# A change to a kernel

A Trainium2 kernel in raw Bass. Each change is traced through the code before it is run; then its result is given, and at the end why.

## The inputs

From the reference program:

~~~python
D_MODEL = 1024
BATCH = 1
SEQ = 512
DEPTH = 1
CHUNK = 64
N_META = 16
SB_HEADS = 4
SB_HEAD_DIM = 64
SB_WIDTH = SB_HEADS * SB_HEAD_DIM
SSM_WIDTH = D_MODEL // 2
SSM_GROUP = 16
SSM_GROUPS = SSM_WIDTH // SSM_GROUP
SSM_STATE = 64
FFN_DIM = ((8 * D_MODEL // 3 + 127) // 128) * 128
CONV_WIDTH = 3
Q_BLOCK = 128
N_BRANCH = 2
IN_WIDTH = 3 * SB_WIDTH + SSM_WIDTH + N_BRANCH * D_MODEL
RMS_EPS = 1e-6
DT_MIN = 1e-3
DT_MAX = 1e-1
A_RE_MAX = -1e-4
kernel_name = "hybrid_stickbreak_s5_convffn"
_drawn_inputs = setup_inputs
def setup_inputs(seed: int = 0) -> dict:
    key = jax.random.key(seed)
    ks = jax.random.split(key, 24)
    f32 = jnp.float32
    nrm = lambda k, shape, s: (jax.random.normal(k, shape, f32) * s).astype(f32)
    n_idx = jnp.arange(SSM_STATE, dtype=f32)
    log_step = jax.random.uniform(ks[8], (DEPTH, SSM_GROUPS), f32,
                                  math.log(DT_MIN), math.log(DT_MAX))
    return {
        "x": nrm(ks[0], (BATCH, SEQ, D_MODEL), 1.0),
        "meta_tokens": nrm(ks[1], (N_META, D_MODEL), 1.0),
        "norm1_g": 1.0 + nrm(ks[2], (DEPTH, D_MODEL), 0.01),
        "w_in": nrm(ks[3], (DEPTH, D_MODEL, IN_WIDTH), D_MODEL ** -0.5),
        "q_norm_g": 1.0 + nrm(ks[4], (DEPTH, SB_HEAD_DIM), 0.01),
        "k_norm_g": 1.0 + nrm(ks[5], (DEPTH, SB_HEAD_DIM), 0.01),
        "ssm_a_re": -0.5 * (1.0 + nrm(ks[6], (DEPTH, SSM_GROUPS, SSM_STATE), 0.01)),
        "ssm_a_im": math.pi * n_idx + nrm(ks[7], (DEPTH, SSM_GROUPS, SSM_STATE), 0.01),
        "ssm_log_step": log_step,
        "ssm_b_re": nrm(ks[9], (DEPTH, SSM_GROUPS, SSM_STATE, SSM_GROUP), (2 * SSM_GROUP) ** -0.5),
        "ssm_b_im": nrm(ks[10], (DEPTH, SSM_GROUPS, SSM_STATE, SSM_GROUP), (2 * SSM_GROUP) ** -0.5),
        "ssm_c_re": nrm(ks[11], (DEPTH, SSM_GROUPS, SSM_GROUP, SSM_STATE), (2 * SSM_STATE) ** -0.5),
        "ssm_c_im": nrm(ks[12], (DEPTH, SSM_GROUPS, SSM_GROUP, SSM_STATE), (2 * SSM_STATE) ** -0.5),
        "ssm_d": nrm(ks[13], (DEPTH, SSM_GROUPS, SSM_GROUP), 1.0),
        "w_glu": nrm(ks[14], (DEPTH, SSM_WIDTH, SSM_WIDTH), SSM_WIDTH ** -0.5),
        "b_glu": nrm(ks[15], (DEPTH, SSM_WIDTH), 0.01),
        "w_attn_proj": nrm(ks[16], (DEPTH, SB_WIDTH, D_MODEL), SB_WIDTH ** -0.5),
        "w_ssm_proj": nrm(ks[17], (DEPTH, SSM_WIDTH, D_MODEL), SSM_WIDTH ** -0.5),
        "w_o": nrm(ks[18], (DEPTH, D_MODEL, D_MODEL), D_MODEL ** -0.5),
        "norm2_g": 1.0 + nrm(ks[19], (DEPTH, D_MODEL), 0.01),
        "w_up": nrm(ks[20], (DEPTH, D_MODEL, 2 * FFN_DIM), D_MODEL ** -0.5),
        "conv_w": nrm(ks[21], (DEPTH, CONV_WIDTH, 2 * FFN_DIM), CONV_WIDTH ** -0.5),
        "conv_b": nrm(ks[22], (DEPTH, 2 * FFN_DIM), 0.01),
        "w_down": nrm(ks[23], (DEPTH, FFN_DIM, D_MODEL), FFN_DIM ** -0.5),
    }
def setup_inputs(seed=0):
    import zlib
    import numpy as np
    out = dict(_drawn_inputs(seed))
    spreads = {}
    factors = {'norm1_g': 8.0,
     'q_norm_g': 8.0,
     'k_norm_g': 8.0,
     'ssm_a_re': 64.0,
     'ssm_a_im': 40.408,
     'ssm_log_step': 40.328,
     'ssm_b_re': 57.776,
     'ssm_b_im': 57.92,
     'ssm_c_re': 57.32,
     'ssm_c_im': 57.576,
     'b_glu': 58.151,
     'norm2_g': 31.598,
     'conv_b': 32.596}
    for name, (base, spread) in spreads.items():
        noise = np.random.default_rng([zlib.crc32(name.encode()), seed]).standard_normal(out[name].shape)
        drawn = base * np.exp(spread * noise) if base else spread * noise
        out[name] = __import__('jax').numpy.asarray(drawn.astype(out[name].dtype))
    for name, factor in factors.items():
        out[name] = (out[name] * factor).astype(out[name].dtype)
    return out
~~~

## The kernel

This version passes the check below. Parts that the changes do not touch are left out, as marked.

~~~python
from contextlib import ExitStack
import concourse.bass as bass
from concourse import mybir
F32 = mybir.dt.float32
F32R = mybir.dt.float32r
BF16 = mybir.dt.bfloat16
ALU = mybir.AluOpType
ACT = mybir.ActivationFunctionType
P = 128
D = 1024
SEQ = 512
META = 16
L = META + SEQ
LATE0 = 12
LL = L - LATE0
HL, HLL = L // 2, LL // 2
KD = D // P
# ... lines 18 to 20 left out
GROUPS, GH, ST = 32, 16, 64
KS = SW // P
PAIRS = GROUPS // 2
# ... lines 24 to 26 left out
TT_ROWS = 88
NTT = L // TT_ROWS
T8 = 8
NC = L // T8
# ... lines 31 to 45 left out
(S_STEP, S_MAG, S_SIN, S_SINH, S_COS, S_TH, S_LST, S_LRE, S_N, S_FR, S_FI, S_D2, S_D4, S_DEN, S_NR,
 S_T1, S_T2) = range(17)
U_SSM, U_K, U_V, U_Q, U_GATE, U_GLU, U_PROJ, U_WO, U_UP, U_DOWN, U_END = \
    0, 4, 6, 8, 10, 26, 28, 36, 44, 88, 104
KEY0 = (0, 128, 256, 384, 400)
REGIONS = ((0, 0, 0, 12, 256), (0, 244, 1, 128, 256),
           (1, 0, 0, 256, 528), (2, 0, 1, 256, 528),
           (3, 0, 2, 256, 528), (3, 272, 3, 384, 528), (3, 416, 4, 512, 528))
BANK_COLS = (372, 272, 272, 432)
BANK_OFF = (0, 372, 644, 916)
# ... lines 56 to 63 stand in the diff
         13: [("state", 2)], 14: [("prep", 3)], 15: [("readout", 2)],
         16: [("state", 3)], 17: [("readout", 3)],
         18: [("scores", 0)], 19: [("suffix", 0)], 20: [("values", 0), ("scores", 1)],
         21: [("suffix", 1)], 22: [("values", 1), ("scores", 2), ("gelu", 0)],
         23: [("suffix", 2), ("gelu", 1)], 24: [("values", 2), ("scores", 3)],
         25: [("suffix", 3)], 26: [("values", 3)]}
MOVES = {2: [("u_write", 0)], 3: [("u_write", 1)], 4: [("u_write", 2), ("u_read", 0)],
# ... lines 71 to 73 left out
ROW_ARE, ROW_AIM, ROW_STEP, ROW_SKIP = 0, 32, 64, 96
COL_CW, COL_CB, COL_N2, COL_BG, COL_QG, COL_KG, NCOLS = 0, 132, 176, 184, 188, 189, 190
# ... lines 76 to 81 left out
def bank_cols(b):
    return slice(BANK_OFF[b], BANK_OFF[b] + BANK_COLS[b])
def shared_queries(region, other):
    return max(region[3], other[3]), min(region[4], other[4])
def hybrid_trunk(nc, x, meta_tokens, norm1_g, w_in, q_norm_g, k_norm_g, ssm_a_re, ssm_a_im,
# ... lines 87 to 91 left out
    with ctx:
# ... lines 93 to 96 left out
        def sem(name):
            return ctx.enter_context(nc.semaphore(name))
        ps = ctx.enter_context(nc.psum_tensor("ps", [P, 8, 512], F32))
# ... lines 100 to 102 left out
        xh = sb("xh", [P, KD, L], F32R)
        xl = sb("xl", [P, KD, L], F32R)
        hT = sb("hT", [P, KD, L])
        ident = sb("ident", [P, P])
        ones = sb("ones", [P, P])
        cols = sb("cols", [P, NCOLS])
# ... lines 109 to 160 left out
        skip_i = alloc(early, "skip_i", [GH, GROUPS, GH])
        colc = alloc(early, "colc", [P, P])
# ... lines 163 to 176 left out
        aw = alloc(under, "aw", [P, ATT_COLS])
# ... lines 178 to 224 left out
        xt_copied = sem("xt_copied")
        xh_set = sem("xh_set")
# ... lines 227 to 259 left out
        ss_ps = sem("ss_ps")
        ss_v = sem("ss_v")
        rs_a = sem("rs_a")
        normed = sem("normed")
        qz_zero = sem("qz_zero")
        kh_set = sem("kh_set")
        kl_set = sem("kl_set")
# ... lines 267 to 272 stand in the diff
        soft_lo = sem("soft_lo")
        suf_ps = sem("suf_ps")
        prob_set = sem("prob_set")
        prob_hi = sem("prob_hi")
        prob_lo = sem("prob_lo")
        av_ps = sem("av_ps")
        ath_set = sem("ath_set")
# ... lines 280 to 295 left out
        zh_set = sem("zh_set")
# ... lines 297 to 313 left out
        act_link = sem("act_link")
        dve_link = sem("dve_link")
        pool_link = sem("pool_link")
        def psum2(bank, width, part=slice(0, P)):
# ... lines 318 to 344 left out
        def move_taps(eng, r):
# ... lines 346 to 349 left out
            for j in range(T8):
                p0 = GH * (T8 - 1 - j)
                eng.dma_start(toep[p0:p0 + GH, :, GH * j:P],
                              kern[:, :, 0:P - GH * j]).then_inc(kern_out[r], 16)
        block = ctx.enter_context(nc.Block())
        @block.sync
        def _(sp):
# ... lines 357 to 368 left out
            def source(unit):
# ... lines 370 to 379 left out
                if unit < U_PROJ:
                    c0 = 2 * P * (unit - U_GLU)
                    return halved(w_glu[0].rearrange("(k p) c -> p k c", p=P)[:, :, c0:c0 + 2 * P])
                if unit < U_WO:
                    c0 = P * (unit - U_PROJ)
                    return [w[0].rearrange("(k p) c -> p k c", p=P)[:, :, c0:c0 + P]
                            for w in (w_attn_proj, w_ssm_proj)]
                c0 = P * (unit - U_WO)
# ... lines 388 to 420 left out
            def u_read(r):
# ... lines 422 to 425 left out
                for j in range(T8):
                    p0 = GH * (T8 - 1 - j)
                    sp.dma_start(uc[p0:p0 + GH, r % 2], src[j]).then_inc(u_in[r], 16)
            def toep_move(r):
                move_taps(sp, r)
            def y_write(r):
                sp.wait_ge(yg_set, r + 1)
                dst = y_dram[r * P:(r + 1) * P].rearrange("(g h) j c -> j h g c", h=GH)
                for j in range(T8):
                    sp.dma_start(dst[j], yg[GH * j:GH * (j + 1)]).then_inc(y_out[r], 16)
# ... lines 436 to 448 left out
            with sp.Fori(0, KF) as f:
                for part in range(2):
                    sp.wait_ge(lo_ready, f * 2 + (U_UP - 1 + part))
# ... lines 452 to 471 left out
        def _(pool):
# ... lines 473 to 492 left out
            for k in range(KD):
                pool.wait_ge(xt_copied, k + 1)
                if k >= 2:
                    pool.wait_ge(x_acc, k - 1)
                pool.tensor_tensor(kT[:, k % 2], hT[:, k], hT[:, k], ALU.mult).then_inc(x_sq, 1)
# ... lines 498 to 596 left out
            for m in range(KD):
# ... lines 598 to 600 left out
                else:
                    pool.wait_ge(h_acc, m)
                    pool.tensor_tensor(acc[:], acc[:], sqh[m % 2][:], ALU.add).then_inc(h_acc, 1)
# ... lines 604 to 612 left out
        def _(act):
            link = linker(act, act_link)
            def split(unit, slot, n):
                act.wait_ge(raw_in[slot], (unit - slot) * 16 + 32)
                if not isinstance(unit, int) or unit >= 2:
                    act.wait_ge(unit_done, unit - 1)
                act.activation(hi[slot][:, 0:n * P], raw[slot][:, 0:n * P], ACT.Copy)\
                    .then_inc(hi_ready, 1)
# ... lines 621 to 636 left out
            for k in range(KD):
                act.wait_ge(xt_ps, k + 1)
                act.activation(halves(hT[:, k], HL), psum2(4 + 2 * (k % 2), HL), ACT.Copy)\
                    .then_inc(xt_copied, 1)
                act.activation(halves(xh[:, k], HL), psum2(4 + 2 * (k % 2), HL), ACT.Copy,
                               scale=g1[:, k:k + 1]).then_inc(xh_set, 1)
# ... lines 643 to 651 left out
            def spread(_):
                act.wait_ge(rb_v, 1)
                link(act.activation(rb[:], kT[:, 0], ACT.Ln))
                act.activation(rb[:], rb[:], ACT.Exp, scale=-0.5).then_inc(rb_a, 1)
            def norm(i):
                is_k, t, _ = norm_of(i)
                w = L if is_k else LL
                act.wait_ge(ss_v, i + 1)
                link(act.activation(ta[:, 0:w], tb[:, 0:w], ACT.Ln))
                act.activation(ta[:, 0:w], ta[:, 0:w], ACT.Exp, scale=-0.5).then_inc(rs_a, 1)
            def prep(r):
                act.wait_ge(g_t, r + 1)
                for c in range(2):
                    ins = act.activation(win[:, c], ps[:, 4 + c, :], ACT.Copy)
                ins.then_inc(win_set, 1)
            def turn_v(t):
                act.wait_ge(v_t, t + 1)
                c0 = P * t
                act.activation(vh[:, 0:4, c0:c0 + P],
                               ps[:, 4, :].rearrange("p (k c) -> p k c", c=P), ACT.Copy)
                act.activation(vh[:, 4, c0:c0 + P], ps[:, 5, 0:P], ACT.Copy).then_inc(vh_set, 1)
# ... lines 673 to 685 left out
            def head_k(t):
                act.wait_ge(normed, 4)
                if t:
                    act.wait_ge(z_ps, 2 * t)
                act.activation(kh[:], kT[:, t], ACT.Copy).then_inc(kh_set, 1)
            def head_q(h):
                if h >= 2:
                    act.wait_ge(z_ps, h - 1)
                part = slice(DH * (h % 2), DH * (h % 2) + DH)
                act.activation(qzh[h % 2][part, :], qT[part, h // 2, 0:LL], ACT.Copy)\
                    .then_inc(qh_set, 1)
            def scores(h):
# ... lines 698 to 707 stand in the diff
                if h:
                    act.wait_ge(av_ps, h)
                for b in range(AB):
                    act.wait_ge(soft_set, AB * h + b + 1)
                    act.activation(awh[:, bank_cols(b)], aw[:, bank_cols(b)], ACT.Copy)\
                        .then_inc(soft_hi, 1)
            def suffix(h):
# ... lines 715 to 719 left out
                act.wait_ge(soft_lo, AB * h + AB)
                for b in range(AB):
                    act.activation(aw[:, bank_cols(b)], ps[:, 4 + b, 0:BANK_COLS[b]], ACT.Exp)\
                        .then_inc(prob_set, 1)
                for b in range(AB):
                    act.wait_ge(prob_set, AB * h + b + 1)
                    act.activation(awh[:, bank_cols(b)], aw[:, bank_cols(b)], ACT.Copy)\
                        .then_inc(prob_hi, 1)
            def values(h):
                act.wait_ge(av_ps, h + 1)
                part = slice(DH * (h % 2), DH * (h % 2) + DH)
                act.activation(atth[part, h // 2, 0:Q_SPLIT - LATE0],
                               ps[part, 4, 0:Q_SPLIT - LATE0], ACT.Copy)
                act.activation(atth[part, h // 2, Q_SPLIT - LATE0:LL], ps[part, 5, 0:L - Q_SPLIT],
                               ACT.Copy).then_inc(ath_set, 1)
            def gelu(i):
                if i == 0:
                    act.wait_ge(y_in, 16)
                for r in (2 * i, 2 * i + 1):
                    act.activation(gh[:, r].rearrange("p (c j) -> p c j", j=T8),
                                   yT[:, r].rearrange("p j c -> p c j"), ACT.Copy)\
                        .then_inc(gh_set, 1)
            steps = {"spread": spread, "norm": norm, "prep": prep, "readout": readout,
                     "scores": scores,
                     "suffix": suffix, "values": values, "gelu": gelu, "turn_v": turn_v}
            def evacuate(unit):
                if U_K <= unit < U_V or U_Q <= unit < U_GATE:
                    i = unit - U_K if unit < U_V else unit - U_Q + 2
                    is_k, t, _ = norm_of(i)
                    dst, w = (kT, L) if is_k else (qT, LL)
# ... lines 750 to 754 left out
                if unit >= U_GLU:
# ... lines 756 to 758 left out
                    for mm in range(2):
# ... lines 760 to 762 left out
                        act.activation(halves(gt[mm][:], HL), psum2(2 * mm, HL), ACT.Sigmoid,
                                       bias=cols[:, COL_BG + m:COL_BG + m + 1])\
                           .then_inc(glu_sig, 1)
                    act.wait_ge(av_ps, HEADS)
                    for mm in range(2):
                        m = 2 * (unit - U_GLU) + mm
                        act.wait_ge(glu_val, m + 1)
                        act.activation(sh[:, m], gt[mm][:], ACT.Copy).then_inc(sh_set, 1)
# ... lines 771 to 778 left out
            for unit in range(U_PROJ):
                split(unit + 2, unit % 2, tiles_of(unit + 2))
                evacuate(unit)
                for name, i in STEPS.get(unit, []):
                    if name in steps:
                        steps[name](i)
            def mixed_hi(m):
                act.wait_ge(m_sum, m + 1)
                act.activation(mh[:, m], ma[m % 2][:], ACT.Copy).then_inc(mh_set, 1)
            open_gates(0)
            open_gates(1)
            for m in range(KD):
                unit = U_PROJ + m
                split(unit + 2, unit % 2, tiles_of(unit + 2))
                if m + 2 < KD:
                    open_gates(m + 2)
                if m:
                    mixed_hi(m - 1)
# ... lines 797 to 809 stand in the diff
            act.activation(rb[:, 0:LL], rb[:, 0:LL], ACT.Exp, scale=-0.5).then_inc(r2_a, 1)
            act.preload_act_table_set("silu_and_others")
            def cast_product(f, s):
                act.wait_ge(act_p, f + 1)
                act.activation(ah[:, bass.ds(f, 1), :].rearrange("p a c -> p (a c)"), cv[s][:, 1],
                               ACT.Copy).then_inc(ah_set, 1)
            def up(f, s, tiles=KD):
                for part in range(2):
                    split(f * 2 + (U_UP + 2 + part), part, tiles)
# ... lines 819 to 822 left out
                    act.activation(cv[s][:, part], ut[s][:, part, 2:2 + SEQ], ACT.Identity,
                                   bias=cols[:, bass.ds(m + COL_CB, 1)],
                                   scale=cols[:, bass.ds(m + COL_CW, 1)]).then_inc(cv_a, 1)
# ... lines 826 to 838 left out
            def turned(m, s, stored):
# ... lines 840 to 842 left out
                act.activation(yt[s][:], ps[:, 4 + s, :].rearrange("p (t c) -> p t c", c=P),
                               ACT.Copy).then_inc(yt_set, 1)
            def down(m, stored, s):
                for half in range(2):
                    split(m * 2 + (U_DOWN + 2 + half), half, UT)
                turned(m - 1, s, stored)
            for half in range(2):
                split(U_DOWN + 2 + half, half, UT)
# ... lines 851 to 858 left out
        def _(dve):
            link = linker(dve, dve_link)
            def split(unit, slot, n):
                dve.wait_ge(hi_ready, unit + 1)
                dve.tensor_tensor(lo[slot][:, 0:n * P], raw[slot][:, 0:n * P],
                                  hi[slot][:, 0:n * P].bitcast(F32), ALU.subtract)\
                   .then_inc(lo_ready, 1)
# ... lines 866 to 872 left out
            dve.tensor_copy(stack[sr, 0, :].rearrange("r (g p) -> r g p", g=2),
                            lst[sr].unsqueeze(2).broadcast_to([PAIRS, 2, ST]))\
# ... lines 875 to 877 left out
            link(dve.tensor_copy(colc[:], ps[:, 0, 0:P]))
            def x_lo(k):
                dve.wait_ge(xh_set, k + 1)
                dve.scalar_tensor_tensor(xl[:, k], hT[:, k], g1[:, k:k + 1],
                                         xh[:, k].bitcast(F32), ALU.mult, ALU.subtract)\
                   .then_inc(x_ready, 1)
            def add_square(k):
# ... lines 885 to 887 left out
                else:
                    dve.wait_ge(x_acc, k)
                    dve.tensor_tensor(qT[:, 0], qT[:, 0], kT[:, k % 2], ALU.add)\
                       .then_inc(x_acc, 1)
            def s(i):
                return sm[:, i, :]
            def tt(o, a, b, op):
                link(dve.tensor_tensor(s(o), s(a), s(b), op))
            are = colc[:, ROW_ARE:ROW_ARE + PAIRS]
            aim = colc[:, ROW_AIM:ROW_AIM + PAIRS]
            dve.tensor_scalar(s(S_LRE), are, A_RE_MAX, None, ALU.min).then_inc(small_v, 1)
            dve.wait_ge(small_v, 1)
            dve.wait_ge(small_a, 1)
            link(dve.tensor_tensor(s(S_LST), s(S_LRE), s(S_STEP), ALU.mult))
            link(dve.tensor_tensor(s(S_TH), aim, s(S_STEP), ALU.mult))
            link(dve.tensor_scalar(s(S_N), s(S_TH), 1.0 / TWO_PI, ROUND_MAGIC, ALU.mult, ALU.add))
            link(dve.tensor_scalar(s(S_N), s(S_N), ROUND_MAGIC, None, ALU.subtract))
            for c in (CW1, CW2, CW3):
                link(dve.scalar_tensor_tensor(s(S_TH), s(S_N), -c, s(S_TH), ALU.mult, ALU.add))
            dve.tensor_scalar(s(S_TH), s(S_TH), PI_BELOW, -PI_BELOW, ALU.min, ALU.max)\
               .then_inc(small_v, 1)
            split(0, 0, KD)
            dve.wait_ge(g1_set, 1)
            for k in range(KD):
                x_lo(k)
                if k:
                    add_square(k - 1)
# ... lines 915 to 929 stand in the diff
                dve.wait_ge(masks_set, 2)
                link(dve.tensor_tensor(pw[:, 0, 1, :], s(S_MAG), s(S_COS), ALU.mult))
                link(dve.tensor_tensor(pw[:, 1, 1, :], s(S_MAG), s(S_SIN), ALU.mult))
                link(dve.tensor_scalar(s(S_NR), pw[:, 0, 1, :], 1.0, None, ALU.subtract))
                tt(S_T1, S_NR, S_LRE, ALU.mult)
                link(dve.tensor_tensor(s(S_T2), pw[:, 1, 1, :], aim, ALU.mult))
                tt(S_FR, S_T1, S_T2, ALU.add)
                link(dve.tensor_tensor(s(S_T1), pw[:, 1, 1, :], s(S_LRE), ALU.mult))
                link(dve.tensor_tensor(s(S_T2), s(S_NR), aim, ALU.mult))
                tt(S_FI, S_T1, S_T2, ALU.subtract)
                tt(S_FR, S_FR, S_DEN, ALU.mult)
                link(dve.tensor_tensor(s(S_FI), s(S_FI), s(S_DEN), ALU.mult))
                tt(S_D2, S_MAG, S_MAG, ALU.mult)
                tt(S_D4, S_D2, S_D2, ALU.mult)
                dve.tensor_tensor(s(S_D2), s(S_D4), s(S_D4), ALU.mult).then_inc(small_v, 1)
                dve.wait_ge(small_v, 3)
            def powers(_):
                for n in (1, 2, 4):
                    at = [pw[:, c, n:n + 1, :].broadcast_to([P, n, PAIRS]) for c in range(2)]
# ... lines 949 to 953 left out
            def b_factor(_):
                dve.wait_ge(bc_in, 16 * BC_DMAS)
                f = [sm[:, c, :].unsqueeze(2).broadcast_to([P, PAIRS, GH]) for c in (S_FR, S_FI)]
                t = uc[:, 1].rearrange("p g c -> p (g c)")[:, 0:PAIRS * GH]
                cmul(dve, link, both(bb), both(braw), f, t.rearrange("p (r h) -> p r h", h=GH))
                for g in range(2):
                    part = slice(ST * g, ST * g + ST)
                    ins = dve.tensor_copy(bpair[part, :, :, 2 * GH * g:2 * GH * g + GH], bb[part])
# ... lines 962 to 964 left out
            def turns(_):
# ... lines 966 to 969 left out
                link(dve.tensor_copy(decay[:, :, 1:NC], sm[:, S_D2, :].unsqueeze(2)
                                     .broadcast_to([P, PAIRS, NC - 1])))
            def spread(_):
                dve.wait_ge(rb_ps, 1)
                dve.tensor_scalar(halves(kT[:, 0], HL), psum2(6, HL), 1.0 / D, EPS, ALU.mult,
                                  ALU.add).then_inc(rb_v, 1)
# ... lines 976 to 978 left out
            def columns(i):
                dve.wait_ge(cols_t, 2 + i)
                if i:
                    dve.tensor_copy(cols[:], ps[:, 6, 0:NCOLS]).then_inc(cols_set, 1)
# ... lines 983 to 991 left out
            def norm(i):
# ... lines 993 to 997 left out
                dve.tensor_scalar(halves(tb[:, 0:2 * w], w), psum2(4, w), 1.0 / DH, EPS, ALU.mult,
                                  ALU.add).then_inc(ss_v, 1)
# ... lines 1000 to 1004 left out
            def prep(r):
# ... lines 1006 to 1016 left out
            def state(r):
# ... lines 1018 to 1035 left out
                dve.tensor_tensor_scan(flat[1], dec, flat[0], 0.0, ALU.mult, ALU.add)
                link(dve.tensor_tensor_scan(flat[3], dec, flat[2], 0.0, ALU.mult, ALU.add))
# ... lines 1038 to 1047 left out
                link(forward(0, ALU.subtract))
                dve.tensor_tensor(m[0], m[3], cos, ALU.mult)
                link(dve.tensor_tensor(m[2], m[1], sin, ALU.mult))
                forward(1, ALU.add).then_inc(st_set, 1)
            def turn_v(t):
                dve.wait_ge(vh_set, t + 1)
                c = slice(P * t, P * t + P)
                dve.tensor_tensor(vl[:, 0:4, c], ps[:, 4, :].rearrange("p (k c) -> p k c", c=P),
                                  vh[:, 0:4, c].bitcast(F32), ALU.subtract)
                dve.tensor_tensor(vl[:, 4, c], ps[:, 5, 0:P], vh[:, 4, c].bitcast(F32),
                                  ALU.subtract).then_inc(vl_set, 1)
# ... lines 1059 to 1063 left out
            def head_k(t):
                dve.wait_ge(kh_set, t + 1)
                dve.tensor_tensor(kl[:], kT[:, t], kh[:].bitcast(F32), ALU.subtract)\
                   .then_inc(kl_set, 1)
            def head_q(h):
                dve.wait_ge(qh_set, h + 1)
                part = slice(DH * (h % 2), DH * (h % 2) + DH)
                dve.tensor_tensor(qzl[h % 2][part, :], qT[part, h // 2, 0:LL],
                                  qzh[h % 2][part, :].bitcast(F32), ALU.subtract)\
                   .then_inc(ql_set, 1)
            def scores(h):
                def soft_part(b):
                    dve.wait_ge(soft_hi, AB * h + b + 1)
# ... lines 1077 to 1082 stand in the diff
                    dve.scalar_tensor_tensor(aw[:, o], ps[:, 4 + b, 0:BANK_COLS[b]], 0.0,
                                             aw[:, o], ALU.max, ALU.add).then_inc(soft_set, 1)
                    if b >= 2:
                        soft_part(b - 2)
                for b in (AB - 2, AB - 1):
                    soft_part(b)
            def suffix(h):
# ... lines 1090 to 1093 left out
                for b in range(AB):
                    dve.wait_ge(prob_hi, AB * h + b + 1)
                    o = bank_cols(b)
                    dve.tensor_tensor(awl[:, o], aw[:, o], awh[:, o].bitcast(F32), ALU.subtract)\
                       .then_inc(prob_lo, 1)
            def values(h):
                dve.wait_ge(ath_set, h + 1)
                part = slice(DH * (h % 2), DH * (h % 2) + DH)
                for b, a, e in ((4, 0, Q_SPLIT - LATE0), (5, Q_SPLIT - LATE0, LL)):
                    ins = dve.tensor_tensor(attl[part, h // 2, a:e], ps[part, b, 0:e - a],
                                            atth[part, h // 2, a:e].bitcast(F32), ALU.subtract)
# ... lines 1105 to 1109 left out
            def gelu(i):
                for r in (2 * i, 2 * i + 1):
                    dve.wait_ge(gh_set, r + 1)
                    dve.tensor_tensor(by_chunk(gl[:, r]), token_order(yT[:, r]),
                                      by_chunk(gh[:, r]).bitcast(F32), ALU.subtract)\
                       .then_inc(gl_set, 1)
            def glu(unit):
# ... lines 1117 to 1121 left out
                for mm, m in enumerate(tiles):
                    dve.wait_ge(sh_set, m + 1)
                    dve.tensor_tensor(sl[:, m], gt[mm][:], sh[:, m].bitcast(F32), ALU.subtract)\
# ... lines 1125 to 1150 left out
            steps = {"spread": spread, "columns": columns, "small": small, "powers": powers,
# ... lines 1152 to 1155 left out
                     "turn_v": turn_v}
            def tiles_of(unit):
                return 6 if U_PROJ <= unit < U_WO else KD
            for unit in range(U_PROJ):
                if unit == 0:
                    split(2, 0, KD)
                    spread(0)
                if unit < U_GLU:
                    evacuate(unit)
                if unit:
                    split(unit + 2, unit % 2, tiles_of(unit + 2))
                if U_GLU <= unit:
                    glu(unit)
                for name, i in STEPS.get(unit, []):
                    if name in steps and name != "spread":
                        steps[name](i)
            def mixed_lo(m):
                dve.wait_ge(mh_set, m + 1)
                dve.tensor_tensor(ml[:, m], ma[m % 2][:], mh[:, m].bitcast(F32), ALU.subtract)\
                   .then_inc(ml_set, 1)
            for m in range(KD):
                unit = U_PROJ + m
                split(unit + 2, unit % 2, tiles_of(unit + 2))
# ... lines 1179 to 1191 left out
            mixed_lo(KD - 1)
            def z_lo(m):
                dve.wait_ge(zh_set, m + 1)
                dve.scalar_tensor_tensor(xl[:, m, 0:LL], hT[:, m, LATE0:L],
                                         cols[:, COL_N2 + m:COL_N2 + m + 1],
                                         xh[:, m, 0:LL].bitcast(F32), ALU.mult, ALU.subtract)\
# ... lines 1198 to 1210 stand in the diff
            dve.wait_ge(r2_a, 1)
            newton(rb[:, 0:LL], nv[:], sqh[0][:]).then_inc(r2_set, 1)
            dve.wait_ge(r2_set, 1)
            def product_lo(f, s_):
                dve.wait_ge(ah_set, f + 1)
                at = bass.ds(f, 1)
                dve.tensor_tensor(al[:, at, :].rearrange("p a c -> p (a c)"), cv[s_][:, 1],
                                  ah[:, at, :].bitcast(F32).rearrange("p a c -> p (a c)"),
                                  ALU.subtract).then_inc(al_set, 1)
            def up(f, s_, tiles=KD):
                for part in range(2):
                    dve.wait_ge(unit_done, f * 2 + (U_UP + 1 + part))
                    if part == 0 and not (isinstance(f, int) and f < 2):
                        dve.wait_ge(cv_v, f * 2 - 2)
                    dve.tensor_tensor(halves(ut[s_][:, part], HLL), psum2(4 * s_ + 2 * part, HLL),
                                      halves(rb[:, 0:LL], HLL), ALU.mult).then_inc(up_v, 1)
                    split(f * 2 + (U_UP + 2 + part), part, tiles)
                    for tap in (1, 2):
# ... lines 1229 to 1232 left out
                        w = cols[:, bass.ds(f + (COL_CW + (2 * tap + part) * KF), 1)]
                        dve.scalar_tensor_tensor(cv[s_][:, part],
                                                 ut[s_][:, part, 2 + tap:2 + tap + SEQ], w,
                                                 cv[s_][:, part], ALU.mult, ALU.add)\
                           .then_inc(cv_mid if tap == 1 else cv_v, 1)
                    if part == 0 and not (isinstance(f, int) and f < 1):
                        product_lo(f - 1, 1 - s_)
            up(0, 0)
            up(1, 1)
            with dve.Fori(1, KF // 2 - 1) as ff:
                for s_ in range(2):
                    up(ff * 2 + s_, s_)
# ... lines 1245 to 1247 left out
            def down(m, s_):
                for half in range(2):
                    if not isinstance(m, int) or m < KD - 1:
                        split(m * 2 + (U_DOWN + 2 + half), half, UT)
# ... lines 1252 to 1254 left out
                dve.tensor_tensor(yo[s_][:], ps[:, s_, :],
                                  hT[:, bass.ds(m, 1), META:L].rearrange("p a c -> p (a c)"),
                                  ALU.add).then_inc(y_add, 1)
# ... lines 1258 to 1265 left out
        def _(pe):
# ... lines 1267 to 1291 left out
            pe.transpose(ps[:, 0, P:P + KD], gain[:], ident[0:KD, 0:KD]).then_inc(cols_t, 1)
# ... lines 1293 to 1295 left out
            for k in range(KD):
                if k >= 2:
                    pe.wait_ge(xt_copied, k - 1)
                    pe.wait_ge(xh_set, k - 1)
                b = 4 + 2 * (k % 2)
                for i in range(NTT):
                    c0 = (i % 3) * TT_ROWS
# ... lines 1303 to 1305 left out
            def spread(_):
# ... lines 1307 to 1311 left out
            def columns(i):
# ... lines 1313 to 1325 left out
            def norm(i):
# ... lines 1327 to 1333 left out
            def prep(r):
                pe.wait_ge(g_ready, r + 1)
                for c in range(2):
                    for i in range(RP):
                        ins = pe.transpose(ps[:, 4 + c, i * P:(i + 1) * P],
                                           g_in[:, c, i].rearrange("p j h -> p (j h)"), ident[:])
                ins.then_inc(g_t, 1)
                pe.wait_ge(h_ready, r + 1)
                for i in range(RP):
                    for c in range(2):
                        ins = pe.matmul(ps[0:3 * GH, 6, i * P:(i + 1) * P],
# ... lines 1345 to 1348 left out
            def state(r):
# ... lines 1350 to 1366 left out
                        ins = pe.matmul(o, hout[r % 2][:, c, g // 2, 1:T8 + 1, :]
                                        .rearrange("p i h -> p (i h)"),
                                        xst[:, c, g % 2, g // 2, :], start=False, stop=c == 1)
                ins.then_inc(y_ps, 1)
            def turn_v(t):
                pe.wait_ge(drained, U_V + t + 1)
                for kb in range(5):
# ... lines 1374 to 1383 stand in the diff
                            pe.matmul(ps[:, 4 + bank, c0:c0 + q1 - q0],
                                      kk[:, KEY0[kb]:KEY0[kb] + P],
                                      qq[h % 2][:, q0 - LATE0:q1 - LATE0],
                                      start=n == 0 and i == 0, stop=False, skip_group_check=True)
                        if kb == 4:
                            ins = pe.matmul(ps[:, 4 + bank, c0:c0 + META], ident_bf[:],
                                            mask_last[:], start=False, stop=True,
                                            skip_group_check=True)
                        elif q0 < KEY0[kb] + P:
                            n_ = KEY0[kb] + P - q0
                            ins = pe.matmul(ps[:, 4 + bank, c0:c0 + n_], ident_bf[:],
                                            mask[:, P - n_:P], start=False, stop=True,
                                            skip_group_check=True)
                ins.then_inc(z_ps, 1)
            def soft_cols(part, region, q0, q1):
                a = BANK_OFF[region[0]] + region[1] + q0 - region[3]
                return part[:, a:a + q1 - q0]
            def suffix(h):
                pe.wait_ge(soft_lo, AB * h + AB)
                for g in REGIONS:
                    for part in (awh, awl):
                        ins = pe.matmul(ps[:, 4 + g[0], g[1]:g[1] + g[4] - g[3]], negtri[:],
                                        soft_cols(part, g, g[3], g[4]), start=False, stop=True,
                                        skip_group_check=True)
                    for later in REGIONS:
                        q0, q1 = shared_queries(g, later)
                        if later[2] > g[2] and q0 < q1:
                            o = g[1] + q0 - g[3]
                            for part in (awh, awl):
                                ins = pe.matmul(ps[:, 4 + g[0], o:o + q1 - q0], negones[:],
                                                soft_cols(part, later, q0, q1), start=False,
                                                stop=True, skip_group_check=True)
                ins.then_inc(suf_ps, 1)
            def values(h):
                if h == 0:
                    pe.wait_ge(vl_set, 2)
                pe.wait_ge(prob_lo, AB * h + AB)
                t = h // 2
                for low, bank, origin in ((True, 4, LATE0), (False, 5, Q_SPLIT)):
                    mine = [g for g in REGIONS if (g[4] == Q_SPLIT) == low]
                    for n, g in enumerate(mine):
                        a = BANK_OFF[g[0]] + g[1]
                        for i, (vv, ww) in enumerate(((vh, awh), (vh, awl), (vl, awh))):
                            ins = pe.matmul(ps[:, bank, g[3] - origin:g[4] - origin],
                                            vv[:, g[2], t * P:(t + 1) * P],
                                            ww[:, a:a + g[4] - g[3]], start=n == 0 and i == 0,
                                            stop=n == len(mine) - 1 and i == 2,
                                            skip_group_check=True)
                ins.then_inc(av_ps, 1)
# ... lines 1433 to 1444 stand in the diff
                if name in ("spread", "prep", "readout", "scores") or (name, i) == ("columns", 1):
                    for s_, n in used67:
                        pe.wait_ge(s_, n)
                steps[name](i)
                if name == "spread":
                    used67[:] = [(rb_v, 1)]
                if name == "columns" and i == 0:
                    used45[:] = [(ct_set, 1)]
                if name == "columns" and i == 1:
                    used67[:] = [(cols_set, 1)]
                if name == "norm":
                    used45[:] = [(ss_v, i + 1)]
                if name == "turn_v":
                    used45[:] = [(vl_set, i + 1)]
                if name == "prep":
                    used45[:] = [(win_set, i + 1)]
                    used67[:] = [(kern_set, i + 1)]
                if name == "state":
                    used45[:] = [(st_read, i + 1)]
                if name == "readout":
                    used67[:] = [(yg_set, i + 1)]
                if name == "values":
                    used45[:] = [(atl_set, i + 1)]
                    used67[:] = []
# ... lines 1469 to 1474 left out
            for unit in range(U_PROJ):
# ... lines 1476 to 1484 left out
                bank = 2 * slot
# ... lines 1486 to 1500 left out
            for m in range(KD):
# ... lines 1502 to 1513 left out
                product(unit % 2, 2, KS, b + 2, HLL, (sh, sl), LATE0).then_inc(unit_done, 1)
# ... lines 1515 to 1523 left out
            def up_unit(f, s, part, ready=None):
                pe.wait_ge(lo_ready, f * 2 + (U_UP + 1 + part))
# ... lines 1526 to 1593 left out
~~~

## The check

Each version is built for the chip and then run in the instruction-level simulator with its race detector on. The run must end, and the outputs must be finite and agree with the reference within bounds. A version can fail by a data race, a semaphore race, a deadlock, NaN or inf, wrong values, a read of memory that it has not written, or a refusal by the build. The simulator fills memory that was never written with NaN and refuses most reads of bytes that still belong to an earlier tile.

## Change 1, to the kernel above

~~~diff
--- before.py
+++ after.py
@@ -56,8 +56,8 @@
 ATT_COLS = 1348
 AB = 4
 Q_SPLIT = 256
-STEPS = {0: [("spread", 0), ("columns", 0), ("small", 0), ("powers", 0)],
-         1: [("columns", 1), ("b_factor", 0)], 4: [("norm", 0)], 5: [("prep", 0), ("norm", 1)],
+STEPS = {0: [("spread", 0), ("columns", 0), ("small", 0)],
+         1: [("columns", 1), ("powers", 0)], 2: [("b_factor", 0)], 4: [("norm", 0)], 5: [("prep", 0), ("norm", 1)],
          6: [("turn_v", 0)], 7: [("turn_v", 1), ("turns", 0), ("state", 0)],
          8: [("prep", 1), ("norm", 2)], 9: [("readout", 0), ("norm", 3)],
          10: [("state", 1)], 11: [("prep", 2)], 12: [("readout", 1)],
@@ -267,6 +267,7 @@
         qh_set = sem("qh_set")
         ql_set = sem("ql_set")
         z_ps = sem("z_ps")
+        z_abs = sem("z_abs")
         z_ln = sem("z_ln")
         soft_set = sem("soft_set")
         soft_hi = sem("soft_hi")
@@ -698,10 +699,15 @@
                 act.wait_ge(z_ps, h + 1)
                 if h:
                     act.wait_ge(prob_lo, AB * h)
-                for b in range(4):
+                for b in (0, 1):
                     ins = act.activation(aw[:, bank_cols(b)], ps[:, 4 + b, 0:BANK_COLS[b]], ACT.Abs)
                 link(ins)
-                link(act.activation(aw[:], aw[:], ACT.Exp, scale=-1.0))
+                for b in range(AB):
+                    if b >= 2:
+                        act.wait_ge(z_abs, 2 * h + b - 1)
+                    o = bank_cols(b)
+                    ins = act.activation(aw[:, o], aw[:, o], ACT.Exp, scale=-1.0 if b < 2 else 1.0)
+                link(ins)
                 for b in range(AB):
                     o = bank_cols(b)
                     act.activation(aw[:, o], aw[:, o], ACT.Ln, bias=1.0).then_inc(z_ln, 1)
@@ -797,13 +803,15 @@
             mixed_hi(KD - 1)
             for m in range(KD):
                 unit = U_WO + m
-                split(unit + 2, unit % 2, KD)
+                if m < KD - 1:
+                    split(unit + 2, unit % 2, KD)
                 act.wait_ge(h_set, m + 1)
+                act.activation(xh[:, m, 0:LL], hT[:, m, LATE0:L], ACT.Copy,
+                               scale=cols[:, COL_N2 + m:COL_N2 + m + 1]).then_inc(zh_set, 1)
                 if m >= 2:
                     act.wait_ge(h_acc, m - 1)
                 act.activation(sqh[m % 2][:], hT[:, m, LATE0:L], ACT.Square).then_inc(h_sq, 1)
-                act.activation(xh[:, m, 0:LL], hT[:, m, LATE0:L], ACT.Copy,
-                               scale=cols[:, COL_N2 + m:COL_N2 + m + 1]).then_inc(zh_set, 1)
+            split(U_UP + 1, 1, KD)
             act.preload_act_table_set("natural_log_exp_and_others")
             act.wait_ge(ss2_v, 1)
             link(act.activation(rb[:, 0:LL], nv[:], ACT.Ln))
@@ -915,15 +923,15 @@
                 if k == 4:
                     split(1, 1, KD)
             add_square(KD - 1)
+            tt(S_T1, S_LRE, S_LRE, ALU.mult)
+            link(dve.tensor_tensor(s(S_T2), aim, aim, ALU.mult))
+            tt(S_DEN, S_T1, S_T2, ALU.add)
+            link(dve.reciprocal(s(S_DEN), s(S_DEN)))
+            link(dve.tensor_tensor(skip_i[:], ident[0:GH, 0:GH].unsqueeze(1)
+                                   .broadcast_to([GH, GROUPS, GH]),
+                                   colc[0:GH, ROW_SKIP:ROW_SKIP + GROUPS].unsqueeze(2)
+                                   .broadcast_to([GH, GROUPS, GH]), ALU.mult))
             def small(_):
-                tt(S_T1, S_LRE, S_LRE, ALU.mult)
-                link(dve.tensor_tensor(s(S_T2), aim, aim, ALU.mult))
-                tt(S_DEN, S_T1, S_T2, ALU.add)
-                link(dve.reciprocal(s(S_DEN), s(S_DEN)))
-                link(dve.tensor_tensor(skip_i[:], ident[0:GH, 0:GH].unsqueeze(1)
-                                       .broadcast_to([GH, GROUPS, GH]),
-                                       colc[0:GH, ROW_SKIP:ROW_SKIP + GROUPS].unsqueeze(2)
-                                       .broadcast_to([GH, GROUPS, GH]), ALU.mult))
                 dve.wait_ge(small_a, 2)
                 tt(S_T1, S_SINH, S_SINH, ALU.mult)
                 link(dve.tensor_scalar(s(S_COS), s(S_T1), -2.0, 1.0, ALU.mult, ALU.add))
@@ -1077,6 +1085,17 @@
                     o = bank_cols(b)
                     dve.tensor_tensor(awl[:, o], aw[:, o], awh[:, o].bitcast(F32), ALU.subtract)\
                        .then_inc(soft_lo, 1)
+                dve.wait_ge(z_ps, h + 1)
+                if h:
+                    dve.wait_ge(prob_lo, AB * h)
+                for b in (2, 3):
+                    z = ps[:, 4 + b, 0:BANK_COLS[b]]
+                    ins = dve.tensor_scalar(aw[:, bank_cols(b)], z, 0.0, None, ALU.min)
+                link(ins)
+                for b in (2, 3):
+                    o = bank_cols(b)
+                    dve.scalar_tensor_tensor(aw[:, o], aw[:, o], 2.0, ps[:, 4 + b, 0:BANK_COLS[b]],
+                                             ALU.mult, ALU.subtract).then_inc(z_abs, 1)
                 for b in range(AB):
                     dve.wait_ge(z_ln, AB * h + b + 1)
                     o = bank_cols(b)
@@ -1198,13 +1217,15 @@
                    .then_inc(z_ready, 1)
             for m in range(KD):
                 unit = U_WO + m
-                split(unit + 2, unit % 2, KD)
                 dve.wait_ge(unit_done, unit + 1)
                 dve.tensor_tensor(halves(hT[:, m, LATE0:L], HLL), psum2(2 * (m % 2), HLL),
                                   halves(hT[:, m, LATE0:L], HLL), ALU.add).then_inc(h_set, 1)
+                if m < KD - 1:
+                    split(unit + 2, unit % 2, KD)
                 if m:
                     z_lo(m - 1)
             z_lo(KD - 1)
+            split(U_UP + 1, 1, KD)
             dve.wait_ge(ss2_ps, 1)
             dve.tensor_scalar(halves(nv[:], HLL), psum2(4, HLL), 1.0 / D, EPS, ALU.mult, ALU.add)\
                .then_inc(ss2_v, 1)
@@ -1374,10 +1395,15 @@
                     ins = pe.transpose(ps[:, 4 + kb // 4, (kb % 4) * P:(kb % 4 + 1) * P],
                                        vT[t][:, KEY0[kb]:KEY0[kb] + P], ident[:])
                 ins.then_inc(v_t, 1)
+            used45 = [(xt_copied, KD), (xh_set, KD)]
+            used67 = [(xt_copied, KD), (xh_set, KD)]
             def scores(h):
                 pe.wait_ge(kl_set, h // 2 + 1)
                 pe.wait_ge(ql_set, h + 1)
-                for bank in range(4):
+                for bank in (2, 3, 0, 1):
+                    if bank == 0:
+                        for s_, n in used45:
+                            pe.wait_ge(s_, n)
                     mine = [g for g in REGIONS if g[0] == bank]
                     for n, (_, c0, kb, q0, q1) in enumerate(mine):
                         for i, (kk, qq) in enumerate(((kh, qzh), (kh, qzl), (kl, qzh))):
@@ -1433,12 +1459,10 @@
             steps = {"spread": spread, "columns": columns,
                      "norm": norm, "prep": prep, "state": state, "readout": readout,
                      "scores": scores, "suffix": suffix, "values": values, "turn_v": turn_v}
-            used45 = [(xt_copied, KD), (xh_set, KD)]
-            used67 = [(xt_copied, KD), (xh_set, KD)]
             def run(name, i):
                 if name == "scores" and i == 0:
                     pe.wait_ge(masks_set, 4)
-                if (name in ("norm", "turn_v", "prep", "state", "scores")
+                if (name in ("norm", "turn_v", "prep", "state")
                         or (name, i) == ("columns", 0)):
                     for s_, n in used45:
                         pe.wait_ge(s_, n)
~~~

### Trace

1. The hunks, in order.
 - `STEPS`: `powers` moves from unit 0 to unit 1, after `columns` 1. `b_factor` moves from unit 1 to unit 2.
 - Semaphores: new `z_abs`.
 - ACT `scores`: Abs only for parts 0 and 1 (PSUM banks 4, 5); Exp per part, with waits on `z_abs`; touches `aw`.
 - ACT W_O loop: split of the last unit moved after the loop; `xh`/`zh_set` now before `sqh`/`h_sq`.
 - DVE: the first five operations of `small` hoisted ahead of it; touches `sm`, `skip_i`.
 - DVE `scores`: min and multiply-subtract for parts 2 and 3 (banks 6, 7) into `aw`, incrementing `z_abs`.
 - DVE W_O loop: the residual add comes before the split; the last split is moved.
 - PE `scores`: bank order (2, 3, 0, 1), with the `used45` waits before bank 0; `used45` and `used67` defined earlier; "scores" dropped from the `used45` condition in `run`.

2. `STEPS`. DVE at unit 0 runs `small`; at unit 1 `columns(1)`, then `powers`; at unit 2 `b_factor`. Does a reader of `pw` come in between? `small` writes `pw[:, c, 1]` and `powers` extends it. `b_factor` uses `S_FR` and `S_FI`, set in `small`. `prep` 0 is at unit 5, after all three. `b_factor` borrows `uc[:, 1]`, which `u_read` fills with slot `r % 2`. The printed `MOVES` has `u_read` 0 at unit 4, which is slot 0. The wait inside `u_read` is left out, so nothing is shown broken here.

3. Hoisted arithmetic. `S_LRE` comes from the first `small_v` increment, with a wait on 1, and `aim` lies in `colc`, linked. `S_DEN` is next used in `small` by `tt(S_FR, S_FR, S_DEN, ...)`. `S_T1` is rewritten by `tt(S_T1, S_SINH, S_SINH, ...)` in the same queue, after a linked reciprocal and a linked `skip_i`. `ident` was already consumed by the transposes that produced `colc`. Closed.

4. `z_abs` counts. Each head gives 2. ACT waits `2 * h + b - 1`: for h=0, 1 and 2; for h=1, 3 and 4; for h=3, 7 and 8. All match, and the only increments come from the DVE queue in order. For the value, DVE forms 2*min(z,0) - z = -|z|, and Exp uses scale 1.0 for b>=2. That equals exp(-|z|). Closed.

5. New DVE operands. `tensor_scalar` has one PSUM input, and `scalar_tensor_tensor` has `aw` in SBUF and one PSUM bank, so at most one PSUM tensor input each. `link(ins)` after the two mins covers the read-back of `aw`. For h>=1, is the old `aw` free? `dve.wait_ge(prob_lo, AB * h)` comes after all of the previous head's Exp, `awh` copy and `awl` subtract. For h=0, `z_ps` 1 stands behind PE's waits on `kl_set` and `ql_set`; what lies under `aw` is left out.

6. Do ACT and DVE meet in one bank? ACT's Abs reads banks 4 and 5; the new DVE operations read 6 and 7. DVE's later max over bank 4 waits `z_ln`, which follows ACT's Abs. Closed between these two engines.

7. PE waits. `used45` is changed in place by `used45[:] =`, so the closure sees current contents. For scores(1), after values(0), `used67` is empty and banks 6 and 7 are written before `atl_set` is waited. Their last readers were the suffix Exps; `pe.wait_ge(prob_lo, AB * h + AB)` in `values` is behind them. Banks 4 and 5 are read by `values` on ACT and DVE, and the `atl_set` wait precedes bank 0. Closed.

8. PE `scores`, the increment. The three product matmuls are written `pe.matmul(ps[:, 4 + bank, c0:...` with no `ins =`. Only the mask matmuls assign `ins`, under `if kb == 4` or `elif q0 < KEY0[kb] + P`. Which is the last assignment in each order?
 - Bank 2: region (2,0,1,256,528). Test 256 < 128+128 is false: no assignment.
 - Bank 3: regions kb=2 (256 < 384), kb=3 (384 < 512), kb=4: assigned three times.
 - Bank 0: kb=0, q0=12 < 128, assigned; kb=1, q0=128 < 256, assigned.
 - Bank 1: region (1,0,0,256,528). Test 256 < 0+128 is false: no assignment.
 
 In the old order 0,1,2,3 the last assignment is the kb=4 mask matmul in bank 3, which is also the last instruction. In the new order 2,3,0,1 the last is the kb=1 mask matmul of bank 0. Three matmuls into `ps[:, 5, 0:272]` are issued after it, for (kh,qzh), (kh,qzl), (kl,qzh).

9. Then `ins.then_inc(z_ps, 1)` attaches to the bank-0 matmul. The Trainium skill's PSUM page says that an engine-attached update fires on completion of that instruction, and its TensorE page says that matmuls complete in program order. So `z_ps` reaches h+1 while all three bank-1 products are still to complete.

10. Does any other wait cover bank 5 for ACT? ACT runs `act.wait_ge(z_ps, h + 1)`, for h>0 also `prob_lo` of the previous head, then for b=1 `act.activation(aw[:, bank_cols(b)], ps[:, 5, 0:272], ACT.Abs)`. Neither wait is raised by the bank-1 matmuls. The read and the PE writes of bank 5 are unordered, from h=0 on. The Abs of bank 4 takes about as long as a few matmuls, so timing may happen to separate them, but nothing orders them. The PSUM page also names a TensorE write beside a ScalarE read of the same bank and quadrant as a collision.

11. The same early `z_ps` frees operands. `head_k(1)` waits `z_ps` >= 2 and rewrites `kh`, and `head_q(h)` waits `z_ps` >= h-1 and rewrites `qzh[h % 2]`, while bank-1 matmuls of the head just counted may still read them. These are further unordered pairs behind the same cause.

12. Could this hang instead? `z_ps` still gains one per head, so all thresholds are met. No cycle: DVE's new wait on `z_ps` depends on PE, whose inputs `kl_set` and `ql_set` come earlier in the DVE queue.

13. W_O loop. For m=7, `unit + 2` is 45 = `U_UP + 1` and slot 43 % 2 = 1, as in `split(U_UP + 1, 1, KD)`. ACT's split waits `unit_done` 44, met after unit 43. DVE's split waits `hi_ready` 46, which ACT gives after `h_sq` 8; that needs `h_set` 8 and `h_acc` 6 from Pool, both given without DVE's last split. Unit 44 was split at m=6. In mid loop, m=3, the DVE add waits `unit_done` 40 for unit 39, whose split was made at m=1. No cycle. `xh[:, m]` before the square changes no operand, and `z_lo(m)` still waits `zh_set`. Closed.

14. Weighing. The arithmetic, the `z_abs` counts and the W_O reordering hold. The bank reorder leaves `z_ps` on a matmul ahead of bank 1's products, so at the first head ACT reads PSUM bank 5 with no order against PE's writes. This missing order exists on every schedule. The operand overwrites of step 11 come later, and wrong values would be only a consequence. The forecast is a data race reported at `scores(0)`.

Verdict before the run: it fails with a data race (chance of passing: 3 in 100).

### Result

The version failed with a data race.

~~~text
PsumBankConflict: PSUM bank conflict (core 0): Activation READ(ps) and the earlier PE WRITE(ps) both use PSUM bank 5, partitions 0-31, and nothing orders them: the earlier instruction is PE instruction #1242 and engine Activation is only synchronized with PE instructions through #1239.
Prior Instruction I-4122 :  PE Matmult out=[dt.float32@ps_set+2560:[[4096, 128], [1, 272]]] in=[dt.float32r@qzh0_set+244:[[516, 128], [1, 272]], dt.float32r@kl_set:[[528, 128], [1, 128]]] start_tensor_calc=False stop_tensor_calc=False tile_size=(128, 128) tile_position=(0, 0) 
Current Instruction I-1022 : ACT Activation out=[dt.float32@aw_set+372:[[1348, 128], [1, 272]]] in=[dt.float32@ps_set+2560:[[4096, 128], [1, 272]], 0, 1, 0] func=ActivationFunctionType.Abs  update:S[act_link]++1
~~~

## Trying a fix

Steps 8 to 10 found this fault. The message's Abs reads bank 5 after synchronizing through PE #1239, the last mask matmul; #1242 is the third bank-1 product. Binding each product to `ins` puts `z_ps` on the true last matmul and keeps the new bank order.

~~~diff
--- before.py
+++ after.py
@@ -1408,5 +1408,5 @@
                     for n, (_, c0, kb, q0, q1) in enumerate(mine):
                         for i, (kk, qq) in enumerate(((kh, qzh), (kh, qzl), (kl, qzh))):
-                            pe.matmul(ps[:, 4 + bank, c0:c0 + q1 - q0],
+                            ins = pe.matmul(ps[:, 4 + bank, c0:c0 + q1 - q0],
                                       kk[:, KEY0[kb]:KEY0[kb] + P],
                                       qq[h % 2][:, q0 - LATE0:q1 - LATE0],
~~~

With order (2, 3, 0, 1), the final assignment is now the bank-1 product of `kl` and `qzh`, issued last, so `z_ps` covers all four banks and the reads of `kh` and `qzh`. Masks still follow their own products, and the counts stay one per head. The remaining risk is a hidden fault in left-out lines: scratch used by the moved `powers` or `b_factor`, or memory under `aw`, which DVE now writes. Passing is more likely than not. Chance of passing: 80 in 100.

The patched version passed the check.

The run confirms that binding `ins` at each product cures the fault in the simulator; the patched version was not run on a chip. No wait was added, and the change with its bank order stays whole, so nothing is given up. The printed `suffix` and `values` bind `ins` at each matmul and need no mending. The moved `powers` and `b_factor`, which the forecast could judge only by guessing at left-out lines, passed with the rest but were not tested alone.

## Why change 1 failed

The deciding rule is in the Trainium skill's PSUM page: an engine-attached update fires when the instruction that holds it completes. Which instruction holds it comes from the code. Before the change the products were unbound too; the order 0 to 3 protected them by ending on the kb=4 mask matmul, the last one issued. A chip is exposed too whenever the `Abs` and the products overlap; that was not run.

The trace in hindsight. The trace's forecast was right. Steps 8 and 9 decided it, and step 10 named the pair that the message reports.

Step 10's remark on how long the bank-4 `Abs` takes was a guess and carried nothing. Step 2 left the wait in `u_read` open, step 5 what lies under `aw`, and step 12 assumed where DVE's `head_k` and `head_q` are called, which is not printed; the pass of the patched version settles these for the simulator only.

Step 11 called the pairs on `kh` and `qzh` unordered, but where ACT calls `head_k` and `head_q`, and what it has waited for by then, is not printed, so neither pair is shown. If they were unordered, the cause was the same early `z_ps`; in the patched version `z_ps` rides on the last matmul, behind all the reads that it releases.

To carry over. When a loop's order changes and an increment is attached after it to a variable bound only in some branches, recompute which instruction the variable holds at the end and which ones are issued after it.
